# Two hybrid layers of gated convolution, RWKV and latent attention

A Trainium2 kernel in Tile, and a series of changes to it. Each change is traced through the code, then its result is given.

The kernel runs two layers, each of which projects a 256-token input through weight groups in `in_group`, feeds a convolution, an RWKV branch and a latent-attention branch, and combines them in `out_proj`. Each projection in `in_group` and `out_proj` splits its operands into a high and a low part on the scalar and vector engines and adds three matmuls per product into PSUM through `mm3`. The three branches are Python generators that `tick` advances between weight chunks, so their instructions are written in between the projection matmuls, and each waits in `until` for the names in `done`. Tiles come from tagged pools with fixed slot counts such as `N4 = 6`, and Tile derives waits from the order in which the code writes and reads each tile. Parameters, constants and positions are loaded by `load_constants`, which `load_x` calls once, at `k0 == 8` of the first group.

## The inputs

The reference program's inputs, by name, type and shape:

~~~text
x: float32 [1, 256, 2048]
positions: int32 [1, 256]
w_in: float32 [2, 2048, 6080]
conv_w: float32 [2, 3, 512]
q_norm_g: float32 [2, 512]
w_uq: float32 [2, 512, 1536]
kv_norm_g: float32 [2, 256]
w_ukv: float32 [2, 256, 2048]
rwkv_mu: float32 [2, 1664]
rwkv_w0: float32 [2, 512]
rwkv_w2: float32 [2, 64, 512]
rwkv_a0: float32 [2, 512]
rwkv_a2: float32 [2, 64, 512]
rwkv_k_k: float32 [2, 512]
rwkv_k_a: float32 [2, 512]
rwkv_r_k: float32 [2, 8, 64]
rwkv_gn_g: float32 [2, 512]
rwkv_gn_b: float32 [2, 512]
w_out: float32 [2, 2048, 2048]
ln_g: float32 [2, 2048]
ln_b: float32 [2, 2048]
~~~

## The kernel

This version passes the check below. Parts that the changes do not touch are left out, as marked.

~~~python
import math
from contextlib import ExitStack
import numpy as np
import concourse.bass as bass
import concourse.tile as tile
from concourse import mybir
from concourse._compat import with_exitstack
F32 = mybir.dt.float32
F32R = mybir.dt.float32r
I32 = mybir.dt.int32
AF = mybir.ActivationFunctionType
ALU = mybir.AluOpType
AX = mybir.AxisListType
P = 128
D = 2048
S = 256
L = 2
NKC = D // P
N4 = 6
NC4 = 5
AHEAD = 1500
WARM = 8
N8 = 9
HEADS = 8
ALPHA = float((2 * L) ** 0.25)
SCALE = float(192.0 ** -0.5)
KAPPA = float(math.exp(-0.5))
LN_EPS = 1e-5
RMS_EPS = 1e-6
GN_EPS = 64e-5
C_CB, C_CC, C_CH, C_CG = 0, 512, 1024, 1536
C_CQ, C_CKV, C_KPE, C_MG = 2048, 2560, 2816, 2880
C_R = 3904
C_WD = C_R + 512
C_K = C_WD + 64
C_V = C_K + 512
C_AD = C_V + 512
C_RG = C_AD + 64
Q_CONV, Q_QG, Q_KVG, Q_MUR, Q_MUWA, Q_MUK, Q_MUV = 0, 12, 16, 18, 22, 23, 27
Q_W0, Q_A0, Q_KK, Q_KA, Q_RK, Q_GNG, Q_GNB, Q_LNG, Q_LNB = 31, 35, 39, 43, 47, 51, 55, 59, 75
NQ = 91
K_ID, K_BONE, K_ONE, K_GM, K_CM, K_IF, K_SG, K_W = 0, 128, 256, 384, 512, 896, 897, 898
GROUPS = ["k", "r", "a", "v", "cc", "ch", "cb", "cg", "cq", "rg", "mg0", "mg1"]
COLS = {
# ... lines 45 to 49 left out
def constants():
    c = np.zeros((P, K_W), np.float32)
    i = np.arange(P)
    c[:, K_ID:K_ID + P] = np.eye(P)
    c[:, K_BONE:K_BONE + P] = (i[:, None] // 64) == (i[None, :] // 64)
    c[:, K_ONE:K_ONE + P] = 1.0
    s, t = i[:, None] % 64, np.arange(64)[None, :]
    c[:, K_GM:K_GM + 64] = s < t
    c[:, K_GM + 64:K_GM + 128] = s <= t
    caus = np.where(i[None, :] <= i[:, None], 0.0, -1e30)
    c[:, K_CM:K_CM + 128] = caus
    c[:, K_CM + 256:K_CM + 384] = caus
# ... lines 62 to 64 left out
    e = np.broadcast_to(np.eye(32, dtype=np.float32).reshape(1, 1024), (64, 1024))
    return c, e
def lay_out(inp):
    inp = {k: np.asarray(v) for k, v in inp.items()}
    idx = np.concatenate([np.arange(c, c + w) for g in GROUPS for c, w in COLS[g]])
    w = inp["w_in"][:, :, idx].reshape(L, NKC, P, len(GROUPS), 512)
    o = {"x": inp["x"], "positions": inp["positions"]}
    o["xT"] = inp["x"][0].T.reshape(NKC, P, S).transpose(1, 0, 2)
    o["w_in"] = w.transpose(0, 3, 2, 1, 4)
    o["w_out"] = inp["w_out"].reshape(L, NKC, P, 4, 512).transpose(0, 3, 2, 1, 4)
    q = inp["w_uq"].reshape(L, 4, P, 4, 2, 192)
# ... lines 76 to 82 left out
    o["par"] = np.concatenate([r.reshape(L, -1, P) for r in rows], 1).transpose(2, 0, 1)
    o["wa"] = np.concatenate([inp["rwkv_w2"], inp["rwkv_a2"]], 1)
    o["gb"] = np.stack([inp["ln_g"], inp["ln_b"]], 1)
    o["cst"], o["eye32"] = constants()
    return {k: np.ascontiguousarray(v) for k, v in o.items()}
@with_exitstack
def hybrid_layers(ctx: ExitStack, tc: tile.TileContext, x, positions, xT, w_in, w_out, w_uq, w_ukv, par, wa_in, gb_in,
                  cst, eye32, out, taps=None, depth=L):
    nc = tc.nc
    taps = taps or {}
    PSUM = bass.MemoryType.PSUM
    cp = ctx.enter_context(tc.tile_pool(name="cp", bufs=1))
    pp = ctx.enter_context(tc.tile_pool(name="pp", bufs=4, space=PSUM))
    pm = ctx.enter_context(tc.tile_pool(name="pm", bufs=4, space=PSUM))
    wr = ctx.enter_context(tc.tile_pool(name="wr", bufs=3))
    wh = ctx.enter_context(tc.tile_pool(name="wh", bufs=4))
    sl = ctx.enter_context(tc.tile_pool(name="sl", bufs=1))
    sm = ctx.enter_context(tc.tile_pool(name="sm", bufs=2))
    dr = ctx.enter_context(tc.tile_pool(name="dr", bufs=1, space=bass.MemoryType.DRAM))
    V, A, G, T = nc.vector, nc.scalar, nc.gpsimd, nc.tensor
    def tap(name, ap):
        if name in taps:
            nc.sync.dma_start(taps[name], ap)
    def after(inst, earlier):
        tc.add_manual_dep(inst.ins, earlier.ins.name,
                          mybir.DependencyInfo(mybir.DependencyClass.NoSync, mybir.DependencyReason.DATA),
                          reason="loads no earlier than needed")
    cs = cp.tile([P, K_W], F32, tag="cs", name="cs")
    ident = cs[:, K_ID:K_ID + P]
    bones = cs[:, K_BONE:K_BONE + P]
    ones = cs[:, K_ONE:K_ONE + P]
    gmask = cs[:, K_GM:K_GM + P]
    pars = cp.tile([P, L, NQ], F32, tag="pars", name="pars")
    posi = sm.tile([P, S], I32, tag="rs", name="posi", bufs=2)
    def load_constants(x):
        G.tensor_copy(pars[0:1, 0, 0:1], x[0:1, 0:1])
        nc.gpsimd.dma_start(pars, par)
        nc.gpsimd.dma_start(cs, cst)
        nc.gpsimd.dma_start(posi, positions[0:1, :].to_broadcast([P, S]))
    def slot(tag, name, shape=(P, 4, S), bufs=1, dt=F32):
        return sl.tile(list(shape), dt, tag=tag, name=name, bufs=bufs)
    def s4(name, shape=(P, 4, S), dt=F32):
        return slot("s4", name, shape, N4, dt)
    def c4(name, shape=(P, 4, S), dt=F32):
        return slot("c4", name, shape, NC4, dt)
    def s8(name, shape=(P, 8, S), dt=F32):
        return slot("s8", name, shape, N8, dt)
    def pair(name):
        return s8(name, (P, 2, 4, S), F32R)
    hl = lambda tiles, kc: (tiles[kc // 4][:, 0, kc % 4, :], tiles[kc // 4][:, 1, kc % 4, :])
    hl2 = lambda tiles, kc: (tiles[kc // 4][:, 0, kc % 4:kc % 4 + 2, :], tiles[kc // 4][:, 1, kc % 4:kc % 4 + 2, :])
    def split_in(hi, lo, src):
        A.copy(hi, src)
        V.tensor_tensor(lo, src, hi.bitcast(F32), ALU.subtract)
    xres = x
    xs = [pair(f"x0_{g}") for g in range(4)]
    STEPS = [(0, 1), (1, 1), (2, 2), (4, 2), (6, 2), (8, 4), (12, 4)]
    def load_x(k0, n):
        xt = c4(f"xt0_{k0}", (P, n, S))
        (nc.gpsimd if k0 else nc.sync).dma_start(xt, xT[:, k0:k0 + n, :])
        with tc.high_priority():
            for j in range(0, n, 2):
                m = min(2, n)
                t, at = xs[(k0 + j) // 4], (k0 + j) % 4
                split_in(t[:, 0, at:at + m, :], t[:, 1, at:at + m, :], xt[:, j:j + m, :])
        if k0 == 8:
            load_constants(xt[:, 0, :])
    def warm_up():
        z = s4("zero", (P, 512))
        V.memset(z, 0.0)
        zr = s4("zeror", (P, 512), F32R)
        V.tensor_copy(zr, z)
        pz = pm.tile([P, 512], F32, tag="m", name="pzero")
        for i in range(WARM):
            T.matmul(pz, zr[:, 0:P], zr, start=True, stop=True)
    def load_params(l):
        pq = pars[:, l, :]
        pc = cp.tile([P, 29], F32, tag=f"pc{l}", name=f"pc{l}")
        V.tensor_scalar(pc[:, 0:13], pq[:, Q_MUR:Q_MUR + 13], -1.0, 1.0, ALU.mult, ALU.add)
        V.tensor_scalar(pc[:, 13:21], pq[:, Q_W0:Q_W0 + 8], 0.5, None, ALU.mult)
        V.tensor_scalar(pc[:, 21:25], pq[:, Q_KA:Q_KA + 4], 0.5, None, ALU.mult)
        V.tensor_scalar(pc[:, 25:29], pq[:, Q_KA:Q_KA + 4], -0.5, 1.0, ALU.mult, ALU.add)
        col = lambda j: pq[:, j:j + 1] if j < NQ else pc[:, j - NQ:j - NQ + 1]
        return dict(col=col, om=NQ - Q_MUR, hw=NQ + 13, ha=NQ + 17, hk=NQ + 21, ok=NQ + 25)
    cosT = cp.tile([P, S], F32, tag="cosT", name="cosT")
    sinT = cp.tile([P, S], F32, tag="sinT", name="sinT")
    def rope_tables():
        ang = sm.tile([P, S], F32, tag="rt", name="ang")
        nn = sm.tile([P, S], F32, tag="rt", name="nn")
        V.tensor_copy(ang, posi)
        V.tensor_scalar(ang, ang, cs[:, K_IF:K_IF + 1], None, ALU.mult)
        magic = 12582912.0
        V.tensor_scalar(nn, ang, float(np.float32(1.0 / (2 * math.pi))), magic, ALU.mult, ALU.add)
        V.tensor_scalar(nn, nn, magic, None, ALU.subtract)
        c1 = 6.28125
        c2 = float(np.float32(np.round((2 * math.pi - c1) * 2 ** 20) / 2 ** 20))
        c3 = float(np.float32(2 * math.pi - c1 - c2))
        for c in (c1, c2, c3):
            V.scalar_tensor_tensor(ang, nn, -c, ang, ALU.mult, ALU.add)
        lim = 3.1415925
        V.tensor_scalar(ang, ang, lim, -lim, ALU.min, ALU.max)
        A.activation(sinT, ang, AF.Sin, scale=cs[:, K_SG:K_SG + 1])
        V.scalar_tensor_tensor(nn, ang, -1.0, ang, ALU.mult, ALU.min)
        V.tensor_scalar(nn, nn, math.pi / 2, None, ALU.add)
        A.activation(cosT, nn, AF.Sin)
    running, done = [], set()
    def run(gen):
        running.append(gen)
    def tick(n=1):
        for _ in range(n):
            for g in list(running):
                if next(g, "end") == "end":
                    running.remove(g)
    def until(name):
        while name not in done:
            yield
    def finish(name):
        while name not in done:
            assert running
            tick()
    def split_w(raw, name):
        nk, n = raw.shape[1:]
        k = 1024 // n if n == 256 else 2
        hi = wh.tile([P, k, 1024 // k], F32R, tag="hi", name=f"hi_{name}")
        lo = wh.tile([P, k, 1024 // k], F32R, tag="lo", name=f"lo_{name}")
        with tc.high_priority(AHEAD):
            A.copy(hi[:, 0:nk, 0:n], raw)
            V.tensor_tensor(lo[:, 0:nk, 0:n], raw, hi[:, 0:nk, 0:n].bitcast(F32), ALU.subtract)
        return hi, lo
    def rsqrt(dst, src, scale, ep, shape, name):
        v = sm.tile([P] + shape, F32, tag="nv", name=f"nv_{name}", bufs=1)
        w = sm.tile([P] + shape, F32, tag="rt", name=f"nw_{name}")
        V.tensor_scalar(v, src, scale, ep, ALU.mult, ALU.add)
        A.activation(dst, v, AF.Abs_reciprocal_sqrt)
        V.tensor_tensor(w, dst, dst, ALU.mult)
        V.scalar_tensor_tensor(w, w, -0.5, v, ALU.mult, ALU.mult)
        V.scalar_tensor_tensor(dst, w, 1.5, dst, ALU.add, ALU.mult)
    def inv_root(dst, v, shape, name):
        w = sm.tile([P] + shape, F32, tag="nr", name=f"nr_{name}")
        V.tensor_scalar(dst.bitcast(I32), v.bitcast(I32), -0.5, float(0x5F3759DF), ALU.mult, ALU.add)
        for _ in range(3):
            V.tensor_tensor(w, dst, dst, ALU.mult)
            V.scalar_tensor_tensor(w, w, -0.5, v, ALU.mult, ALU.mult)
            V.scalar_tensor_tensor(dst, w, 1.5, dst, ALU.add, ALU.mult)
    def mm3(o, lh, ll, rh, rl, first, last):
        T.matmul(o, lh, rh, start=first, stop=False, skip_group_check=True)
        T.matmul(o, lh, rl, start=False, stop=False, skip_group_check=True)
        T.matmul(o, ll, rh, start=False, stop=last, skip_group_check=True)
    def weights(src, n, k0, nk, name, raw=None):
        if raw is None:
            raw = wr.tile([P, 4, n] if n < 512 else [P, 4, 512], F32, tag="raw", name=f"w_{name}")
        nc.sync.dma_start(raw[:, 0:nk], src[:, k0:k0 + nk, :])
        d = 4 if n == 256 else 2
        return [(k0 + k, split_w(raw[:, k:min(k + d, nk)], f"{name}_{k}")) for k in range(0, nk, d)]
    def in_group(l, xs, name):
        ps = [pp.tile([P, 2, S], F32, tag="acc", name=f"u_{name}{l}_{i}") for i in range(2)]
        first = l == 0 and name == GROUPS[0]
        if first:
            warm_up()
        for k0, step in STEPS if first else [(k, 4) for k in (0, 4, 8, 12)]:
            raw = None
            if first:
                load_x(k0, step)
                raw = s4(f"w_first{k0}", (P, step, 512)) if step < 4 else None
            for k2, (hi, lo) in weights(w_in[l, GROUPS.index(name)], 512, k0, step, f"{name}{l}_{k0}", raw):
                for kc in range(k2, min(k2 + 2, k0 + step)):
                    k = kc - k2
                    for b in range(4):
                        mm3(ps[b // 2][:, b % 2, :], hi[:, k, b * P:(b + 1) * P], lo[:, k, b * P:(b + 1) * P],
                            *hl(xs, kc), kc == 0 and b % 2 == 0, kc == NKC - 1)
                if not (first and k0 < 2):
                    tick()
        return [ps[0][:, 0, :], ps[0][:, 1, :], ps[1][:, 0, :], ps[1][:, 1, :]], ps
    def gate(ps2, name):
        th = sm.tile([P, 2, S], F32, tag="b2", name=f"th_{name}", bufs=3)
        with tc.high_priority(AHEAD):
            A.activation(th, ps2, AF.Tanh, scale=0.5)
        sg = sm.tile([P, 2, S], F32, tag="b2", name=f"sg_{name}", bufs=3)
        with tc.high_priority(AHEAD):
            V.scalar_tensor_tensor(sg, th, 1.0, ps2, ALU.add, ALU.mult)
        return sg
    UNITS = [(h, c) for c in range(4) for h in range(HEADS)]
    def shift_mix(pq, dst, u, mcol):
        col = pq["col"]
        with tc.high_priority(AHEAD):
            A.activation(dst, u, AF.Identity, scale=col(mcol + pq["om"]))
            V.scalar_tensor_tensor(dst[:, 1:S], u[:, 0:S - 1], col(mcol), dst[:, 1:S], ALU.mult, ALU.add)
    chunks = lambda a: a.rearrange("p (c t) -> p c t", t=64)
    halves = [slice(0, 64), slice(64, 128)]
    def rwkv(l, pq, u, t):
        yield from until(f"k{l}")
        yield from rwkv_k(l, pq, t, u["k"][0])
        yield from until(f"r{l}")
        yield from rwkv_r(l, pq, t, u["r"][0])
        yield from until(f"a{l}")
        yield from rwkv_decay(l, pq, t, u["a"][0][0])
        yield from rwkv_scale(l, pq, t)
        yield from rwkv_products(l, t)
        inv = rwkv_inverse(l, t)
        while f"v{l}" not in done:
            next(inv)
            yield
        yield from rwkv_v(l, pq, t, u["v"][0])
        fill = rwkv_pairs(l, t)
        while True:
            a, b = next(inv, "end"), next(fill, "end")
            if a == b == "end":
                break
            yield
        yield from rwkv_chain(l, t)
        done.add(f"chain{l}")
        yield from rwkv_norm(l, pq, t)
        yield from until(f"rg{l}")
        yield from rwkv_gate(l, t, u["rg"][1])
    def rwkv_k(l, pq, st, uk):
        col = pq["col"]
        kx, ksq, kkn, rn = s4(f"kx{l}"), s4(f"ksq{l}"), s4(f"kkn{l}"), s4(f"rn{l}")
        for b in range(4):
            shift_mix(pq, kx[:, b, :], uk[b], Q_MUK + b)
            if b % 2:
                yield
        for b in range(4):
            A.activation(kkn[:, b, :], kx[:, b, :], AF.Identity, scale=col(Q_KK + b))
            A.activation(ksq[:, b, :], kkn[:, b, :], AF.Square)
            if b % 2:
                yield
        for b2 in range(2):
            pn = pm.tile([P, 2, S], F32, tag="m", name=f"pn{l}_{b2}")
            T.matmul(pn, bones, ksq[:, 2 * b2:2 * b2 + 2, :], start=True, stop=True)
            V.tensor_scalar(ksq[:, 2 * b2:2 * b2 + 2, :], pn, 1e-24, None, ALU.max)
        yield
        A.activation(rn, ksq, AF.Abs_reciprocal_sqrt)
        V.tensor_tensor(ksq, ksq, rn, ALU.mult)
        V.scalar_tensor_tensor(ksq, ksq, -0.5, rn, ALU.mult, ALU.mult)
        yield
        V.scalar_tensor_tensor(rn, ksq, 1.5, rn, ALU.add, ALU.mult)
        V.tensor_tensor(kkn, kkn, rn, ALU.mult)
        st.update(kx=kx, kkn=kkn)
    def rwkv_r(l, pq, st, ur):
        rx = s4(f"rx{l}")
        for b in range(4):
            shift_mix(pq, rx[:, b, :], ur[b], Q_MUR + b)
            if b % 2:
                yield
        st["rx"] = rx
    def rwkv_decay(l, pq, st, us):
        col = pq["col"]
        wa = sm.tile([P, 512], F32, tag="b2", name=f"wa{l}", bufs=3)
        nc.gpsimd.dma_start(wa, wa_in[l])
        wa_x = sm.tile([P, S], F32, tag="rs", name=f"wax{l}", bufs=2)
        shift_mix(pq, wa_x, us, Q_MUWA)
        A.activation(wa_x[0:64, :], wa_x[0:64, :], AF.Tanh)
        cuma = s8(f"cuma{l}", (P, 4, 4, 96))
        cumb = s8(f"cumb{l}", (P, 4, 4, 96))
        V.memset(cuma[:, :, :, 0:32], 0.0)
        V.memset(cumb[:, :, :, 0:32], 0.0)
        tha = s4(f"tha{l}")
        yield
        for b in range(4):
            pw = pm.tile([P, S], F32, tag="m", name=f"pw{l}_{b}")
            T.matmul(pw, wa[0:64, b * P:(b + 1) * P], wa_x[0:64, :], start=True, stop=True)
            A.activation(cuma[:, b, :, 32:96], pw.rearrange("p (c t) -> p c t", c=4), AF.Tanh,
                         scale=0.5, bias=col(pq["hw"] + b))
            pa = pm.tile([P, S], F32, tag="m", name=f"pa{l}_{b}")
            T.matmul(pa, wa[64:128, b * P:(b + 1) * P], wa_x[64:128, :], start=True, stop=True)
            A.activation(tha[:, b, :], pa, AF.Tanh, scale=0.5, bias=col(pq["ha"] + b))
            if b % 2:
                yield
        ca = cuma.rearrange("p b c t -> p (b c) t")
        cb = cumb.rearrange("p b c t -> p (b c) t")
        V.tensor_scalar(ca[:, :, 32:96], ca[:, :, 32:96], 0.5, 0.5, ALU.mult, ALU.add)
        for d in (1, 2, 4, 8, 16, 32):
            V.tensor_tensor(cb[:, :, 32:96], ca[:, :, 32:96], ca[:, :, 32 - d:96 - d], ALU.add)
            ca, cb = cb, ca
            yield
        pe = slot("pe", f"pe{l}", (P, 16, 65))
        V.memset(pe[:, :, 0:1], 1.0)
        A.activation(pe[:, :, 1:65], ca[:, :, 32:96], AF.Exp, scale=-KAPPA)
        pinv = s4(f"pinv{l}")
        A.activation(pinv.rearrange("p b (c t) -> p (b c) t", t=64), ca[:, :, 32:96], AF.Exp, scale=KAPPA)
        st.update(pe=pe, pinv=pinv, tha=tha)
        yield
    def rwkv_scale(l, pq, st):
        col = pq["col"]
        kx, kkn, rx, tha, pe, pinv = (st[k] for k in ("kx", "kkn", "rx", "tha", "pe", "pinv"))
        kp = s4(f"kp{l}")
        for b in range(4):
            A.activation(kp[:, b, :], tha[:, b, :], AF.Identity, scale=col(pq["hk"] + b), bias=col(pq["ok"] + b))
# ... lines 371 to 393 left out
    def rwkv_v(l, pq, st, uv):
# ... lines 395 to 401 left out
        for b2 in range(2):
            pb = pm.tile([P, 2, S], F32, tag="m", name=f"pb{l}_{b2}")
# ... lines 404 to 407 left out
    def rwkv_products(l, st):
        ar, bk = st["ar"], st["bk"]
        gs = [s8(f"gs{l}_{i}", (P, 2, HEADS, P)) for i in range(2)]
        for c in range(4):
            cc = slice(c * 64, (c + 1) * 64)
            for par in range(2):
                r = halves[par]
                pg = pm.tile([P, 4, P], F32, tag="m", name=f"pg{l}_{c}_{par}")
# ... lines 416 to 425 left out
    def rwkv_inverse(l, st):
        gs = st["gs"]
        bd = dr.tile([64, 32, 32], F32, tag=f"bd{l}", name=f"bd{l}")
# ... lines 429 to 443 left out
        for j in range(31, 0, -1):
            w = 32 - j
            tm = sm.tile([64, j, w], F32, tag="rt", name=f"tm{l}_{j}")
# ... lines 447 to 453 left out
        xd = dr.tile([64, 32, 32], F32, tag=f"xd{l}", name=f"xd{l}")
        nc.sync.dma_start(xd, xi)
        xq = s4(f"xq{l}", (P, 4, 4, 64))
        xt1 = sm.tile([P, 4, 4, 32], F32, tag="s", name=f"xt1{l}")
# ... lines 458 to 471 left out
        zs = sm.tile([P, 16, 32], F32, tag="pts", name=f"zs{l}")
        for par in range(2):
            a0_, b0_ = par * 64, par * 64 + 32
            pz = pm.tile([P, 16, 32], F32, tag="m", name=f"pz{l}_{par}")
# ... lines 476 to 481 left out
        for par in range(2):
            a0_, b0_ = par * 64, par * 64 + 32
            px = pm.tile([P, 16, 32], F32, tag="m", name=f"px{l}_{par}")
# ... lines 485 to 491 left out
    def rwkv_pairs(l, st):
# ... lines 493 to 495 left out
        for b2 in range(2):
            for par in range(2):
                r = halves[par]
                pk = pm.tile([P, 2, 4, 64], F32, tag="m", name=f"pk{l}_{b2}_{par}")
# ... lines 500 to 506 left out
        for b2 in range(2):
            for par in range(2):
                r, o = halves[par], halves[1 - par]
                pv = pm.tile([P, 2, 4, 64], F32, tag="m", name=f"pv{l}_{b2}_{par}")
# ... lines 511 to 519 left out
        for c2 in range(2):
            pq_ = pm.tile([P, 2, 4, 64], F32, tag="m", name=f"pq{l}_{c2}")
# ... lines 522 to 532 left out
    def rwkv_chain(l, st):
# ... lines 534 to 537 left out
        def out(c, state):
            cc = slice(c * 64, (c + 1) * 64)
            yr = halves[c % 2]
            for par in range(2):
                py = pm.tile([P, 4, 64], F32, tag="m", name=f"py{l}_{c}_{par}")
                for b in range(4):
                    h = 2 * b + par
                    T.matmul(py[yr, b, :], gs[c // 2][:, c % 2, h, 64:128], uvt[:, c, h, :], start=True, stop=state is None)
                    if state is not None:
                        T.matmul(py[yr, b, :], ar[rs[par], b, 1, cc], state[rs[par], b, :], start=False, stop=True)
                A.copy(y[:, c // 2].rearrange("p (b q) t -> p b q t", q=2)[yr, :, par, :], py[yr])
        for c in range(4):
            cc = slice(c * 64, (c + 1) * 64)
            if state is None:
                rhs = qs[:, 0]
            else:
                pr_ = pm.tile([P, 4, 64], F32, tag="m", name=f"prh{l}_{c}")
                for b in range(4):
                    for par in range(2):
                        T.matmul(pr_[rs[par], b, :], ar[rs[par], b, 0, cc], state[rs[par], b, :], start=True, stop=True)
                rhs = slot("rhs", f"rhs{l}_{c}", (P, 4, 64), 2)
                V.tensor_tensor(rhs, pr_, qs[:, c], ALU.add)
                yield
            pu = pm.tile([P, 4, 64], F32, tag="m", name=f"pu{l}_{c}")
            for b in range(4):
                for par in range(2):
                    T.matmul(pu[rs[par], b, :], xq[rs[par], c, b, :], rhs[rs[par], b, :], start=True, stop=True)
            for par in range(2):
                dst = uvt[:, c].rearrange("p (b q) t -> p b q t", q=2)[rs[par], :, par, :]
                if par == 0:
                    V.tensor_copy(dst, pu[rs[par]])
                else:
                    A.copy(dst, pu[rs[par]])
            yield
            if c < 3:
                pst = pm.tile([P, 4, 64], F32, tag="m", name=f"pst{l}_{c}")
                for b in range(4):
                    for par in range(2):
                        h = 2 * b + par
                        T.matmul(pst[rs[par], b, :], bkt[:, c, h, :], uvt[:, c, h, :], start=True, stop=True)
                new = slot("st", f"st{l}_{c}", (P, 4, 64), 2)
                pc_ = pe[:, c::4, 64:65].to_broadcast([P, 4, 64])
                if state is None:
                    V.tensor_tensor(new, pst, pc_, ALU.mult)
                else:
                    V.tensor_tensor(new, pst, state, ALU.add)
                    V.tensor_tensor(new, new, pc_, ALU.mult)
                out(c, state)
                state = new
                yield
            else:
                out(c, state)
                yield
        st["y"] = y
    def rwkv_norm(l, pq, st):
# ... lines 593 to 595 left out
        mean = sm.tile([P, 16], F32, tag="gm", name=f"gm{l}")
        V.tensor_reduce(mean, yf, AX.X, ALU.add)
        V.tensor_scalar(mean, mean, 1.0 / 64, None, ALU.mult)
        V.tensor_tensor(yf, yf, mean.unsqueeze(2).to_broadcast([P, 16, 64]), ALU.subtract)
        sq = s4(f"gsq{l}", (P, 16, 64))
        A.activation(sq, yf, AF.Square)
        yield
        var = sm.tile([P, 16], F32, tag="gv", name=f"gv{l}")
        V.tensor_reduce(var, sq, AX.X, ALU.add)
        rs_ = sm.tile([P, 16], F32, tag="grs", name=f"grs{l}", bufs=1)
        V.tensor_scalar(var, var, 1.0 / 64, GN_EPS, ALU.mult, ALU.add)
        inv_root(rs_, var, [16], f"g{l}")
        yield
        V.tensor_tensor(yf, yf, rs_.unsqueeze(2).to_broadcast([P, 16, 64]), ALU.mult)
        yield
        yy = s4(f"yy{l}")
        for b2 in range(2):
            pt = pm.tile([P, 2, S], F32, tag="m", name=f"pt{l}_{b2}")
            for bb in range(2):
                b = b2 * 2 + bb
                for a in range(2):
                    T.transpose(pt[:, bb, a * P:(a + 1) * P],
                                y[:, a, 2 * b:2 * b + 2, :].rearrange("p h t -> p (h t)"), ident)
            for bb in range(2):
                b = b2 * 2 + bb
                A.activation(yy[:, b, :], pt[:, bb, :], AF.Identity, scale=col(Q_GNG + b), bias=col(Q_GNB + b))
            bs = slice(b2 * 2, b2 * 2 + 2)
            V.tensor_tensor(yy[:, bs, :], yy[:, bs, :], bon[:, bs, :], ALU.add)
            yield
        st["yy"] = yy
    def rwkv_gate(l, st, urg):
        yy = st["yy"]
        st["mr"] = pair(f"mr{l}")
        for b2 in range(2):
            bs = slice(b2 * 2, b2 * 2 + 2)
            sg = gate(urg[b2], f"rg{l}_{b2}")
            V.scalar_tensor_tensor(yy[:, bs, :], sg, 0.5, yy[:, bs, :], ALU.mult, ALU.mult)
            split_in(*hl2([st["mr"]], b2 * 2), yy[:, bs, :])
            yield
    def latent(l, pq, u, t):
        col = pq["col"]
        yield from until(f"a{l}")
        t["kpe"] = slot("kpe", f"kpe{l}", (P, S))
        with tc.high_priority(AHEAD):
            rope(t["kpe"], u["a"][0][1], f"k{l}")
        kv = squares(l, "kv", [u["a"][1][1]], 2)
        yield from until(f"cq{l}")
        q = squares(l, "q", u["cq"][1], 4)
        yield
        t["hl"] = yield from rms(l, "kv", *kv, 2, Q_KVG, col)
        t["hlq"] = yield from rms(l, "q", *q, 4, Q_QG, col)
        done.update((f"kvn{l}", f"qn{l}"))
        yield from until(f"uq{l}")
        yield from mla_attend(l, t)
        for half in range(2):
            yield from until(f"mg{half}{l}")
            yield from mla_gate(l, t, half, u[f"mg{half}"][1])
        done.add(f"ma{l}")
    def squares(l, name, us, nb):
        c = c4(f"c{name}{l}", (P, nb, S))
        sqs = []
        with tc.high_priority(AHEAD):
            for i, u in enumerate(us):
                sq = sm.tile([P, 2, S], F32, tag="b2", name=f"s{name}{l}_{i}", bufs=3)
# ... lines 660 to 664 left out
        rs_ = sm.tile([P, S], F32, tag="rs", name=f"sum{name}{l}", bufs=2)
        V.tensor_tensor(rs_, sqs[0][:, 0, :], sqs[0][:, 1, :], ALU.add)
        return c, rs_
    def rms(l, name, c, rs_, nb, gcol, col):
        pr_ = pm.tile([P, S], F32, tag="m", name=f"prs{name}{l}")
# ... lines 670 to 684 left out
    def rope(dst, ps, name):
        tmp = sm.tile([P, S], F32, tag="rt", name=f"rt_{name}")
        V.tensor_tensor(dst, ps, cosT, ALU.mult)
        for q in range(4):
            o = slice(q * 32, q * 32 + 32)
            i = slice((q ^ 1) * 32, (q ^ 1) * 32 + 32)
            V.tensor_tensor(tmp[o, :], ps[i, :], sinT[o, :], ALU.mult)
        V.tensor_tensor(dst, dst, tmp, ALU.add)
    def mla_kv(l, st):
# ... lines 694 to 696 left out
        for h2 in range(4):
            (_, (whi, wlo)), = weights(w_ukv[l, h2], 512, 0, 2, f"ukv{l}_{h2}")
            pk = pp.tile([P, 2, S], F32, tag="acc", name=f"pkn{l}_{h2}")
            pv = pp.tile([P, 2, S], F32, tag="acc", name=f"pvt{l}_{h2}")
# ... lines 701 to 715 left out
    def mla_q(l, st):
# ... lines 717 to 719 left out
        for g in range(4):
            raws = [hl_ for _, hl_ in weights(w_uq[l, g], 384, 0, 4, f"uq{l}_{g}")]
            pn = pp.tile([P, 2, S], F32, tag="acc", name=f"pqn{l}_{g}")
            pe_ = pp.tile([P, S], F32, tag="acc", name=f"pqp{l}_{g}")
# ... lines 724 to 735 left out
    def mla_attend(l, st):
# ... lines 737 to 739 left out
        def scores(h):
            r = halves[h % 2]
            ps = pm.tile([P, 384], F32, tag="m", name=f"sc{l}_{h}")
# ... lines 743 to 745 left out
            s = sm.tile([P, 384], F32, tag="s", name=f"s{l}_{h}")
            mx = sm.tile([P, 6], F32, tag="mx", name=f"mx{l}_{h}")
# ... lines 748 to 758 left out
        def turn(h):
            s = live[h]
            pt = pm.tile([P, 3, P], F32, tag="m", name=f"ptr{l}_{h}")
            for i in range(3):
                T.transpose(pt[:, i, :], s[:, i * P:i * P + P], ident)
            pts = sm.tile([P, 3, P], F32, tag="pts", name=f"pts{l}_{h}")
            A.copy(pts, pt)
            live[h] = pts
        def values(h):
            pts = live.pop(h)
            po = pm.tile([P, S], F32, tag="m", name=f"po{l}_{h}")
            T.matmul(po[:, P:S], vt[:, 1, h, :], pts[:, 2, :], start=True, stop=False, skip_group_check=True)
            T.matmul(po, vt[:, 0, h, :], pts[:, 0:2, :], start=False, stop=True, skip_group_check=True)
            A.copy(qn[:, h, :], po)
# ... lines 773 to 781 left out
    def mla_gate(l, st, half, umg):
        ot = st["ot"]
        m = st[f"ma{half}"] = pair(f"ma{l}_{half}")
        for i in range(2):
            sg = gate(umg[i], f"mg{l}_{half}_{i}")
            h0 = half * 4 + i * 2
            y = ot[:, h0:h0 + 2, :]
            st["mark"] = V.scalar_tensor_tensor(y, sg, 0.5, y, ALU.mult, ALU.mult)
            split_in(*hl2([m], i * 2), y)
            yield
    def conv(l, pq, u, t):
        col = pq["col"]
        yield from until(f"cc{l}")
        x = c4(f"cu{l}")
        with tc.high_priority(AHEAD):
            for i in range(2):
                A.copy(x[:, 2 * i:2 * i + 2, :], u["cc"][1][i])
        yield from until(f"ch{l}")
        with tc.high_priority(AHEAD):
            for i in range(2):
                V.tensor_tensor(x[:, 2 * i:2 * i + 2, :], u["ch"][1][i], x[:, 2 * i:2 * i + 2, :], ALU.mult)
        yield
        y = c4(f"cy{l}")
        for b in range(4):
            A.activation(y[:, b, :], x[:, b, :], AF.Identity, scale=col(Q_CONV + 8 + b))
            for d in (1, 2):
                V.scalar_tensor_tensor(y[:, b, d:S], x[:, b, 0:S - d], col(Q_CONV + 8 - 4 * d + b), y[:, b, d:S],
                                       ALU.mult, ALU.add)
            if b % 2:
                yield
        yield from until(f"cb{l}")
        with tc.high_priority(AHEAD):
            for i in range(2):
                V.tensor_tensor(y[:, 2 * i:2 * i + 2, :], u["cb"][1][i], y[:, 2 * i:2 * i + 2, :], ALU.mult)
        yield from until(f"cg{l}")
        for i in range(2):
            sg = gate(u["cg"][1][i], f"cg{l}_{i}")
            v = y[:, 2 * i:2 * i + 2, :]
            V.scalar_tensor_tensor(v, sg, 0.5, v, ALU.mult, ALU.mult)
            yield
        yield from until(f"chain{l}")
        m = t["mc"] = pair(f"mc{l}")
        for i in range(2):
            split_in(*hl2([m], 2 * i), y[:, 2 * i:2 * i + 2, :])
            yield
    def out_proj(l, ms, xres, last, mark):
        zs, gbs = [], []
        stats = sm.tile([P, 2, 5, 6], F32, tag="bst", name=f"bst{l}")
        mv = sm.tile([P, 2, 2], F32, tag="mv", name=f"mv{l}")
        rstd = sm.tile([P, 2], F32, tag="rstd", name=f"rstd{l}")
        xs = None if last else [pair(f"x{l + 1}_{g}") for g in range(4)]
        xn = out if last else dr.tile([1, S, D], F32, tag=f"x{l}", name=f"xres{l}")
        col = params[l]["col"]
        def add(po, g, at, n, h, i):
            z = zs[g][:, h, at:at + n]
            V.scalar_tensor_tensor(z, z, ALPHA, po, ALU.mult, ALU.add)
            V.bn_stats(stats[:, h, i, :], z)
        def rows(g):
            return xn[0, :, g * 512:(g + 1) * 512].rearrange("(h p) c -> p h c", p=P)
        def norm(h):
            with tc.high_priority(2 * AHEAD):
# ... lines 843 to 845 left out
                for g in range(4):
# ... lines 847 to 853 left out
                    for j0, nj in ([(0, 2), (2, 2)] if g == 0 else [(0, 4)]):
                        pt = pm.tile([P, nj, P], F32, tag="m", name=f"xt{l}_{h}_{g}_{j0}")
                        xf = sm.tile([P, nj, P], F32, tag="b2", name=f"xf{l}_{h}_{g}_{j0}", bufs=3)
                        for j in range(nj):
                            T.transpose(pt[:, j, :], z[:, (j0 + j) * P:(j0 + j + 1) * P], ident)
                        for j in range(nj):
                            kc = g * 4 + j0 + j
                            A.activation(xf[:, j, :], pt[:, j, :], AF.Identity, scale=col(Q_LNG + kc), bias=col(Q_LNB + kc))
                        hi, lo = (xs[g][:, i, j0:j0 + nj, h * P:(h + 1) * P] for i in range(2))
                        V.tensor_copy(hi, xf)
                        V.tensor_tensor(lo, xf, hi.bitcast(F32), ALU.subtract)
        order = [0, 12, 4, 8]
        for g in range(4):
            xr = c4(f"xr{l}_{g}", (P, 2, 512))
            after(nc.scalar.dma_start(xr, xres[0, :, g * 512:(g + 1) * 512].rearrange("(h p) c -> p h c", p=P)), mark)
            zs.append(xr)
            gb = s4(f"gb{l}_{g}", (P, 2, 512))
            after(nc.scalar.dma_start(gb, gb_in[l:l + 1, :, g * 512:(g + 1) * 512].to_broadcast([P, 2, 512])), mark)
            gbs.append(gb)
            for at, n in ([(0, 512)] if g < 3 else [(0, 256), (256, 256)]):
                split = at > 0
                po = [pp.tile([P, n], F32, tag="acc", name=f"po{l}_{g}_{at}_{h}") for h in range(2)]
                ws = []
                for k0 in order:
                    ws += weights(w_out[l, g][:, :, at:at + n], n, k0, 4, f"wo{l}_{g}_{at}_{k0}")
                    if split:
                        continue
                    for k2, (whi, wlo) in ws:
                        for kc in range(k2, k2 + whi.shape[1]):
                            mh, ml = hl(ms, kc)
                            for h in range(2):
                                t = slice(h * P, h * P + P)
                                mm3(po[h], mh[:, t], ml[:, t], whi[:, kc - k2, 0:n], wlo[:, kc - k2, 0:n],
                                    kc == order[0], kc == order[-1] + 3)
                    ws = []
                for h in range(2):
                    if split:
                        t = slice(h * P, h * P + P)
                        for k2, (whi, wlo) in ws:
                            for kc in range(k2, k2 + whi.shape[1]):
                                mh, ml = hl(ms, kc)
                                mm3(po[h], mh[:, t], ml[:, t], whi[:, kc - k2, 0:n], wlo[:, kc - k2, 0:n],
                                    kc == order[0], kc == order[-1] + 3)
                    add(po[h], g, at, n, h, g + (at > 0))
                    if split:
                        norm(h)
        if not last:
            for g in range(4):
                for h in range(2):
                    G.tensor_tensor(zs[g][:, h, :], zs[g][:, h, :], gbs[g][:, 0, :], ALU.mult)
                    G.tensor_tensor(zs[g][:, h, :], zs[g][:, h, :], gbs[g][:, 1, :], ALU.add)
                nc.gpsimd.dma_start(rows(g), zs[g])
        return xn, xs
    if taps.get("free"):
        print("free SBUF", tile.free_sbuf_bytes_per_partition(tc))
    params = []
    for l in range(depth):
        u, t = {}, {}
        def grp(name):
            u[name] = in_group(l, xs, name)
            done.add(f"{name}{l}")
            tick()
        for name in ("k", "r", "a", "v", "cq", "cc", "ch", "cb", "cg"):
            grp(name)
            if name == "k":
                params.append(load_params(l))
                run(rwkv(l, params[l], u, t))
                run(latent(l, params[l], u, t))
                run(conv(l, params[l], u, t))
                tick()
            if l == 0 and name == "k":
                rope_tables()
        finish(f"kvn{l}")
        mla_kv(l, t)
        finish(f"qn{l}")
        mla_q(l, t)
# ... lines 930 to 934 left out
_INS = ["x", "positions", "xT", "w_in", "w_out", "w_uq", "w_ukv", "par", "wa", "gb", "cst", "eye32"]
def kernel(**inputs):
    import concourse.bacc as bacc
    from concourse.bass_utils import run_bass_kernel_spmd
    nc = bacc.Bacc("TRN2", target_bir_lowering=False, num_devices=1)
    arrays, args = {}, []
    laid = lay_out(inputs)
    for name in _INS:
        a = laid[name]
        arrays[f"in_{name}_dram"] = a
        args.append(nc.dram_tensor(f"in_{name}_dram", a.shape, mybir.dt.from_np(a.dtype), kind="ExternalInput").ap())
    args.append(nc.dram_tensor("out_0_dram", (1, S, D), F32, kind="ExternalOutput").ap())
    with tile.TileContext(nc, schedule_with_timeline_sim=True) as tc:
        hybrid_layers(tc, *args)
    r = run_bass_kernel_spmd(nc, [arrays], core_ids=[0])
    return r.results[0]["out_0_dram"]
~~~

## The check

Each version is built for the chip and then run in the instruction-level simulator with its race detector on. The run must end, and the outputs must be finite and agree with the reference within bounds. A version can fail by a data race (a PSUM bank conflict among them), a semaphore race, a deadlock, NaN or inf, wrong values, a read of memory that it has not written, or a refusal by the build. The simulator fills memory that was never written with NaN and refuses most reads of bytes that still belong to an earlier tile. Tile gives a tile its slot at its first write; tiles of one tag take their slots in the order in which the code first writes them, while other ready work may be reordered; a deadlock over slots is found when the kernel is built.

## Change 1, to the kernel above

~~~diff
--- before.py
+++ after.py
@@ -913,14 +913,14 @@
             u[name] = in_group(l, xs, name)
             done.add(f"{name}{l}")
             tick()
+        if l == 0:
+            pars_loaded = True
+        params.append(load_params(l))
+        run(rwkv(l, params[l], u, t))
+        run(latent(l, params[l], u, t))
+        run(conv(l, params[l], u, t))
         for name in ("k", "r", "a", "v", "cq", "cc", "ch", "cb", "cg"):
             grp(name)
-            if name == "k":
-                params.append(load_params(l))
-                run(rwkv(l, params[l], u, t))
-                run(latent(l, params[l], u, t))
-                run(conv(l, params[l], u, t))
-                tick()
             if l == 0 and name == "k":
                 rope_tables()
         finish(f"kvn{l}")
~~~

The calls to `load_params`, `rwkv`, `latent` and `conv` move ahead of the group loop, the extra tick after group `k` goes, and an unused flag is added. Two things are to be checked: whether every part of `pars` that `load_params(0)` reads is written before that read, and whether the generators started early touch no `u` entry before its group's name is in `done`.

`load_params(0)` now stands before the first `grp`. Its first instruction, `V.tensor_scalar(pc[:, 0:13], pq[:, Q_MUR:Q_MUR + 13], -1.0, 1.0, ALU.mult, ALU.add)`, reads columns 18 to 30 of `pars[:, 0, :]`. The writers of `pars` are `G.tensor_copy(pars[0:1, 0, 0:1], x[0:1, 0:1])` and `nc.gpsimd.dma_start(pars, par)`, both in `load_constants`. That function is called under `if k0 == 8:` in `load_x`, at the sixth entry of `STEPS`, inside group `k`.

Dependences follow code order. At the four reads of `load_params` no write of `pars` exists, so none of them waits for a load; the later load of `pars` is ordered behind the reads instead. `pars_loaded = True` is a Python name and orders nothing.

The generators are harmless: `run` only appends, the ticks of group `k` stop in `until` for `k0`, `a0` and `cc0`, and `grp` assigns `u[name]` before `done.add`. The first place breaks: `pc0` is computed from bytes of `pars` that nothing has written.

Verdict: it reads memory that it has not written, or goes out of bounds.

Result: the version read memory that it had not written, or went out of bounds.

~~~text
RuntimeError: Attempt to read data for sbuf tensor pars_79 (id: 7) accessed memory that's uninitialized
~~~

## Change 2, to the kernel above

This one passes the check and is taken as given; a later change starts from it.

~~~diff
--- before.py
+++ after.py
@@ -19,7 +19,6 @@
 N4 = 6
 NC4 = 5
 AHEAD = 1500
-WARM = 8
 N8 = 9
 HEADS = 8
 ALPHA = float((2 * L) ** 0.25)
@@ -108,6 +107,7 @@
                           mybir.DependencyInfo(mybir.DependencyClass.NoSync, mybir.DependencyReason.DATA),
                           reason="loads no earlier than needed")
     cs = cp.tile([P, K_W], F32, tag="cs", name="cs")
+    first_cs = nc.gpsimd.dma_start(cs, cst)
     ident = cs[:, K_ID:K_ID + P]
     bones = cs[:, K_BONE:K_BONE + P]
     ones = cs[:, K_ONE:K_ONE + P]
@@ -145,16 +145,8 @@
                 m = min(2, n)
                 t, at = xs[(k0 + j) // 4], (k0 + j) % 4
                 split_in(t[:, 0, at:at + m, :], t[:, 1, at:at + m, :], xt[:, j:j + m, :])
-        if k0 == 8:
-            load_constants(xt[:, 0, :])
-    def warm_up():
-        z = s4("zero", (P, 512))
-        V.memset(z, 0.0)
-        zr = s4("zeror", (P, 512), F32R)
-        V.tensor_copy(zr, z)
-        pz = pm.tile([P, 512], F32, tag="m", name="pzero")
-        for i in range(WARM):
-            T.matmul(pz, zr[:, 0:P], zr, start=True, stop=True)
+    pars = cp.tile([P, L, NQ], F32, tag="pars", name="pars")
+    first_par = nc.gpsimd.dma_start(pars, par)
     def load_params(l):
         pq = pars[:, l, :]
         pc = cp.tile([P, 29], F32, tag=f"pc{l}", name=f"pc{l}")
@@ -164,6 +156,8 @@
         V.tensor_scalar(pc[:, 25:29], pq[:, Q_KA:Q_KA + 4], -0.5, 1.0, ALU.mult, ALU.add)
         col = lambda j: pq[:, j:j + 1] if j < NQ else pc[:, j - NQ:j - NQ + 1]
         return dict(col=col, om=NQ - Q_MUR, hw=NQ + 13, ha=NQ + 17, hk=NQ + 21, ok=NQ + 25)
+    posi = sm.tile([P, S], I32, tag="rs", name="posi", bufs=2)
+    first_pos = nc.gpsimd.dma_start(posi, positions[0:1, :].to_broadcast([P, S]))
     cosT = cp.tile([P, S], F32, tag="cosT", name="cosT")
     sinT = cp.tile([P, S], F32, tag="sinT", name="sinT")
     def rope_tables():
@@ -213,7 +207,8 @@
         v = sm.tile([P] + shape, F32, tag="nv", name=f"nv_{name}", bufs=1)
         w = sm.tile([P] + shape, F32, tag="rt", name=f"nw_{name}")
         V.tensor_scalar(v, src, scale, ep, ALU.mult, ALU.add)
-        A.activation(dst, v, AF.Abs_reciprocal_sqrt)
+        A.activation(dst, v, AF.Sqrt)
+        V.reciprocal(dst, dst)
         V.tensor_tensor(w, dst, dst, ALU.mult)
         V.scalar_tensor_tensor(w, w, -0.5, v, ALU.mult, ALU.mult)
         V.scalar_tensor_tensor(dst, w, 1.5, dst, ALU.add, ALU.mult)
@@ -225,31 +220,31 @@
             V.scalar_tensor_tensor(w, w, -0.5, v, ALU.mult, ALU.mult)
             V.scalar_tensor_tensor(dst, w, 1.5, dst, ALU.add, ALU.mult)
     def mm3(o, lh, ll, rh, rl, first, last):
-        T.matmul(o, lh, rh, start=first, stop=False, skip_group_check=True)
+        m = T.matmul(o, lh, rh, start=first, stop=False, skip_group_check=True)
         T.matmul(o, lh, rl, start=False, stop=False, skip_group_check=True)
         T.matmul(o, ll, rh, start=False, stop=last, skip_group_check=True)
-    def weights(src, n, k0, nk, name, raw=None):
-        if raw is None:
-            raw = wr.tile([P, 4, n] if n < 512 else [P, 4, 512], F32, tag="raw", name=f"w_{name}")
+        return m
+    def weights(src, n, k0, nk, name):
+        raw = wr.tile([P, 4, n] if n < 512 else [P, 4, 512], F32, tag="raw", name=f"w_{name}")
         nc.sync.dma_start(raw[:, 0:nk], src[:, k0:k0 + nk, :])
         d = 4 if n == 256 else 2
         return [(k0 + k, split_w(raw[:, k:min(k + d, nk)], f"{name}_{k}")) for k in range(0, nk, d)]
     def in_group(l, xs, name):
         ps = [pp.tile([P, 2, S], F32, tag="acc", name=f"u_{name}{l}_{i}") for i in range(2)]
         first = l == 0 and name == GROUPS[0]
-        if first:
-            warm_up()
-        for k0, step in STEPS if first else [(k, 4) for k in (0, 4, 8, 12)]:
-            raw = None
+        steps = [(0, 1), (1, 1), (2, 2)] + [(k, 4) for k in (4, 8, 12)] if first else [(k, 4) for k in (0, 4, 8, 12)]
+        for k0, step in steps:
             if first:
                 load_x(k0, step)
-                raw = s4(f"w_first{k0}", (P, step, 512)) if step < 4 else None
-            for k2, (hi, lo) in weights(w_in[l, GROUPS.index(name)], 512, k0, step, f"{name}{l}_{k0}", raw):
+            for k2, (hi, lo) in weights(w_in[l, GROUPS.index(name)], 512, k0, step, f"{name}{l}_{k0}"):
                 for kc in range(k2, min(k2 + 2, k0 + step)):
                     k = kc - k2
                     for b in range(4):
-                        mm3(ps[b // 2][:, b % 2, :], hi[:, k, b * P:(b + 1) * P], lo[:, k, b * P:(b + 1) * P],
+                        m = mm3(ps[b // 2][:, b % 2, :], hi[:, k, b * P:(b + 1) * P], lo[:, k, b * P:(b + 1) * P],
                             *hl(xs, kc), kc == 0 and b % 2 == 0, kc == NKC - 1)
+                        if first and kc == 2 and b == 0:
+                            for d in (first_cs, first_par, first_pos):
+                                after(d, m)
                 if not (first and k0 < 2):
                     tick()
         return [ps[0][:, 0, :], ps[0][:, 1, :], ps[1][:, 0, :], ps[1][:, 1, :]], ps
@@ -328,7 +323,7 @@
     def rwkv_decay(l, pq, st, us):
         col = pq["col"]
         wa = sm.tile([P, 512], F32, tag="b2", name=f"wa{l}", bufs=3)
-        nc.gpsimd.dma_start(wa, wa_in[l])
+        nc.scalar.dma_start(wa, wa_in[l])
         wa_x = sm.tile([P, S], F32, tag="rs", name=f"wax{l}", bufs=2)
         shift_mix(pq, wa_x, us, Q_MUWA)
         A.activation(wa_x[0:64, :], wa_x[0:64, :], AF.Tanh)
@@ -913,14 +908,14 @@
             u[name] = in_group(l, xs, name)
             done.add(f"{name}{l}")
             tick()
+        if l == 0:
+            pars_loaded = True
+        params.append(load_params(l))
+        run(rwkv(l, params[l], u, t))
+        run(latent(l, params[l], u, t))
+        run(conv(l, params[l], u, t))
         for name in ("k", "r", "a", "v", "cq", "cc", "ch", "cb", "cg"):
             grp(name)
-            if name == "k":
-                params.append(load_params(l))
-                run(rwkv(l, params[l], u, t))
-                run(latent(l, params[l], u, t))
-                run(conv(l, params[l], u, t))
-                tick()
             if l == 0 and name == "k":
                 rope_tables()
         finish(f"kvn{l}")
~~~

## Change 3, to the kernel above

~~~diff
--- before.py
+++ after.py
@@ -309,13 +309,11 @@
         for b2 in range(2):
             pn = pm.tile([P, 2, S], F32, tag="m", name=f"pn{l}_{b2}")
             T.matmul(pn, bones, ksq[:, 2 * b2:2 * b2 + 2, :], start=True, stop=True)
-            V.tensor_scalar(ksq[:, 2 * b2:2 * b2 + 2, :], pn, 1e-24, None, ALU.max)
-        yield
-        A.activation(rn, ksq, AF.Abs_reciprocal_sqrt)
-        V.tensor_tensor(ksq, ksq, rn, ALU.mult)
-        V.scalar_tensor_tensor(ksq, ksq, -0.5, rn, ALU.mult, ALU.mult)
-        yield
-        V.scalar_tensor_tensor(rn, ksq, 1.5, rn, ALU.add, ALU.mult)
+            V.tensor_scalar(rn[:, 2 * b2:2 * b2 + 2, :], pn, 1e-24, None, ALU.max)
+        yield
+        A.activation(rn, rn, AF.Sqrt)
+        V.reciprocal(rn, rn)
+        yield
         V.tensor_tensor(kkn, kkn, rn, ALU.mult)
         st.update(kx=kx, kkn=kkn)
     def rwkv_r(l, pq, st, ur):
~~~

In `rwkv_k` the clamped sums go to `rn` instead of `ksq`, and Sqrt plus `reciprocal` in place replace the reciprocal-root activation and its Newton step. Two things are to be checked: whether both halves of `rn` are written, in the `s4` slot order, before Sqrt reads them, and whether `rn` ends as the inverse norm accurately enough for `kkn`.

`shift_mix` writes `kx` first, the next loop writes `kkn` and then `ksq`, and only afterwards does `V.tensor_scalar(rn[:, 2 * b2:2 * b2 + 2, :], pn, 1e-24, None, ALU.max)` write `rn`. That is the first-write order of the kernel it edits, and these four tiles fit in `N4 = 6` slots. For `b2` 0 and 1 the writes cover blocks 0:2 and 2:4, all 4 x 256 columns. `A.activation(rn, rn, AF.Sqrt)` is written after the loop and reads all of `rn`, so it waits for both halves, and `V.reciprocal(rn, rn)` waits for it.

The matmul with `bones` sums the squares over the 64 rows of a head. The clamp keeps the sum at 1e-24 or more, so the root is at least 1e-12 and the reciprocal at most 1e12, finite in fp32. The Trainium skill ("ScalarE: Activation LUTs") measures Sqrt at 58 ULP at most on [1,2), about 7e-6 relative there, and the reciprocal carries that through; the page gives no measurement for sums outside that range. `kkn` is multiplied by the inverse norm, as it should be.

Verdict: it passes the check.

Result: the version passed the check.

## Change 4, on top of change 2

This one passes the check and is taken as given; a later change starts from it.

~~~diff
--- before.py
+++ after.py
@@ -19,6 +19,7 @@
 N4 = 6
 NC4 = 5
 AHEAD = 1500
+WARM = 8
 N8 = 9
 HEADS = 8
 ALPHA = float((2 * L) ** 0.25)
@@ -112,17 +113,10 @@
     bones = cs[:, K_BONE:K_BONE + P]
     ones = cs[:, K_ONE:K_ONE + P]
     gmask = cs[:, K_GM:K_GM + P]
-    pars = cp.tile([P, L, NQ], F32, tag="pars", name="pars")
-    posi = sm.tile([P, S], I32, tag="rs", name="posi", bufs=2)
-    def load_constants(x):
-        G.tensor_copy(pars[0:1, 0, 0:1], x[0:1, 0:1])
-        nc.gpsimd.dma_start(pars, par)
-        nc.gpsimd.dma_start(cs, cst)
-        nc.gpsimd.dma_start(posi, positions[0:1, :].to_broadcast([P, S]))
     def slot(tag, name, shape=(P, 4, S), bufs=1, dt=F32):
         return sl.tile(list(shape), dt, tag=tag, name=name, bufs=bufs)
-    def s4(name, shape=(P, 4, S), dt=F32):
-        return slot("s4", name, shape, N4, dt)
+    def s4(name, shape=(P, 4, S)):
+        return slot("s4", name, shape, N4)
     def c4(name, shape=(P, 4, S), dt=F32):
         return slot("c4", name, shape, NC4, dt)
     def s8(name, shape=(P, 8, S), dt=F32):
@@ -136,10 +130,9 @@
         V.tensor_tensor(lo, src, hi.bitcast(F32), ALU.subtract)
     xres = x
     xs = [pair(f"x0_{g}") for g in range(4)]
-    STEPS = [(0, 1), (1, 1), (2, 2), (4, 2), (6, 2), (8, 4), (12, 4)]
     def load_x(k0, n):
         xt = c4(f"xt0_{k0}", (P, n, S))
-        (nc.gpsimd if k0 else nc.sync).dma_start(xt, xT[:, k0:k0 + n, :])
+        nc.sync.dma_start(xt, xT[:, k0:k0 + n, :])
         with tc.high_priority():
             for j in range(0, n, 2):
                 m = min(2, n)
@@ -304,13 +297,11 @@
         for b2 in range(2):
             pn = pm.tile([P, 2, S], F32, tag="m", name=f"pn{l}_{b2}")
             T.matmul(pn, bones, ksq[:, 2 * b2:2 * b2 + 2, :], start=True, stop=True)
-            V.tensor_scalar(ksq[:, 2 * b2:2 * b2 + 2, :], pn, 1e-24, None, ALU.max)
-        yield
-        A.activation(rn, ksq, AF.Abs_reciprocal_sqrt)
-        V.tensor_tensor(ksq, ksq, rn, ALU.mult)
-        V.scalar_tensor_tensor(ksq, ksq, -0.5, rn, ALU.mult, ALU.mult)
-        yield
-        V.scalar_tensor_tensor(rn, ksq, 1.5, rn, ALU.add, ALU.mult)
+            V.tensor_scalar(rn[:, 2 * b2:2 * b2 + 2, :], pn, 1e-24, None, ALU.max)
+        yield
+        A.activation(rn, rn, AF.Sqrt)
+        V.reciprocal(rn, rn)
+        yield
         V.tensor_tensor(kkn, kkn, rn, ALU.mult)
         st.update(kx=kx, kkn=kkn)
     def rwkv_r(l, pq, st, ur):
~~~

## Change 5, on top of change 4

~~~diff
--- before.py
+++ after.py
@@ -19,7 +19,6 @@
 N4 = 6
 NC4 = 5
 AHEAD = 1500
-WARM = 8
 N8 = 9
 HEADS = 8
 ALPHA = float((2 * L) ** 0.25)
@@ -589,8 +588,7 @@
         var = sm.tile([P, 16], F32, tag="gv", name=f"gv{l}")
         V.tensor_reduce(var, sq, AX.X, ALU.add)
         rs_ = sm.tile([P, 16], F32, tag="grs", name=f"grs{l}", bufs=1)
-        V.tensor_scalar(var, var, 1.0 / 64, GN_EPS, ALU.mult, ALU.add)
-        inv_root(rs_, var, [16], f"g{l}")
+        rsqrt(rs_, var, 1.0 / 64, GN_EPS, [16], f"g{l}")
         yield
         V.tensor_tensor(yf, yf, rs_.unsqueeze(2).to_broadcast([P, 16, 64]), ALU.mult)
         yield
~~~

`rwkv_norm` now calls `rsqrt` on the raw sum `var` in place of a scaling step and `inv_root`, and the unused `WARM` goes. Two things are to be checked: whether `rsqrt` applies the 1/64 and `GN_EPS` once and leaves the inverse root in `rs_`, and whether the `nv` and `rt` slots it takes can always be released by their earlier users.

`V.tensor_reduce(var, sq, AX.X, ALU.add)` leaves 16 sums of 64 squares per partition, and the separate scaling line is gone. `rsqrt` therefore receives raw sums, and its first instruction forms `v` as var/64 + 64e-5, once. Sqrt and `V.reciprocal` go into `dst`, which is `rs_`; since `v` is at least 6.4e-4, the result is below 40. The Trainium skill ("ScalarE: Activation LUTs") measures Sqrt at 58 ULP at most on [1,2), about 7e-6, and the Newton step that follows squares such an error to about 1e-10, below fp32 resolution. `rs_` ends as the inverse root that multiplies `yf`.

`v` takes the single `nv` slot and `w` one of two `rt` slots. `rsqrt` has no `yield`, so every access to both is written before another generator can ask for those tags. `rope` and `rope_tables` likewise finish with their `rt` tiles inside one call. The `tm` tiles are finished too, because `rwkv` drives `inv` to "end" before `rwkv_chain` and `rwkv_norm`. For the `nv` and `rt` tiles in the lines printed, each wait for a slot points to instructions written earlier, so the slots come free.

Verdict: it passes the check.

Result: the version passed the check.

## Change 6, to the kernel above

~~~diff
--- before.py
+++ after.py
@@ -164,6 +164,8 @@
         V.tensor_scalar(pc[:, 25:29], pq[:, Q_KA:Q_KA + 4], -0.5, 1.0, ALU.mult, ALU.add)
         col = lambda j: pq[:, j:j + 1] if j < NQ else pc[:, j - NQ:j - NQ + 1]
         return dict(col=col, om=NQ - Q_MUR, hw=NQ + 13, ha=NQ + 17, hk=NQ + 21, ok=NQ + 25)
+    posi = sm.tile([P, S], I32, tag="rs", name="posi", bufs=2)
+    first_pos = nc.gpsimd.dma_start(posi, positions[0:1, :].to_broadcast([P, S]))
     cosT = cp.tile([P, S], F32, tag="cosT", name="cosT")
     sinT = cp.tile([P, S], F32, tag="sinT", name="sinT")
     def rope_tables():
@@ -237,14 +239,11 @@
     def in_group(l, xs, name):
         ps = [pp.tile([P, 2, S], F32, tag="acc", name=f"u_{name}{l}_{i}") for i in range(2)]
         first = l == 0 and name == GROUPS[0]
-        if first:
-            warm_up()
-        for k0, step in STEPS if first else [(k, 4) for k in (0, 4, 8, 12)]:
-            raw = None
+        steps = [(0, 1), (1, 1), (2, 2)] + [(k, 4) for k in (4, 8, 12)] if first else [(k, 4) for k in (0, 4, 8, 12)]
+        for k0, step in steps:
             if first:
                 load_x(k0, step)
-                raw = s4(f"w_first{k0}", (P, step, 512)) if step < 4 else None
-            for k2, (hi, lo) in weights(w_in[l, GROUPS.index(name)], 512, k0, step, f"{name}{l}_{k0}", raw):
+            for k2, (hi, lo) in weights(w_in[l, GROUPS.index(name)], 512, k0, step, f"{name}{l}_{k0}"):
                 for kc in range(k2, min(k2 + 2, k0 + step)):
                     k = kc - k2
                     for b in range(4):
@@ -913,14 +912,14 @@
             u[name] = in_group(l, xs, name)
             done.add(f"{name}{l}")
             tick()
+        if l == 0:
+            pars_loaded = True
+        params.append(load_params(l))
+        run(rwkv(l, params[l], u, t))
+        run(latent(l, params[l], u, t))
+        run(conv(l, params[l], u, t))
         for name in ("k", "r", "a", "v", "cq", "cc", "ch", "cb", "cg"):
             grp(name)
-            if name == "k":
-                params.append(load_params(l))
-                run(rwkv(l, params[l], u, t))
-                run(latent(l, params[l], u, t))
-                run(conv(l, params[l], u, t))
-                tick()
             if l == 0 and name == "k":
                 rope_tables()
         finish(f"kvn{l}")
~~~

`posi` is declared again and loaded early, the first group uses fewer steps without warm-up or separate raw tiles, and `load_params` and the generators start before group `k`. Two things are to be checked: whether `posi`, loaded also by `load_constants`, is complete and ordered when `rope_tables` reads it, and whether `pars` is written before `load_params(0)` reads it.

`posi` is a local name bound twice, and `load_constants` looks it up when it is called, after the second binding. Both `first_pos` and the load in `load_constants` therefore write the second tile, with the same positions. The first tile is never written and takes no slot. Tile orders the second write behind the first, and `rope_tables`, called after `grp("k")`, reads behind both. The shortened `steps` still holds (8, 4), so that call happens. This place holds.

`pars` has no early load. Its writers remain `G.tensor_copy(pars[0:1, 0, 0:1], x[0:1, 0:1])` and `nc.gpsimd.dma_start(pars, par)` in `load_constants`, reached at the fifth of six steps inside group `k`. `params.append(load_params(l))` now precedes the group loop. Its first instruction reads `pq[:, Q_MUR:Q_MUR + 13]`, columns 18 to 30 of layer 0, when no write of `pars` stands earlier in the code. No edge holds it for the load; the load is ordered behind it. The read meets memory never written, so `pc0` would come from bytes that nothing has set.

Verdict: it reads memory that it has not written, or goes out of bounds.

Result: the version read memory that it had not written, or went out of bounds.

~~~text
RuntimeError: Attempt to read data for sbuf tensor pars_79 (id: 7) accessed memory that's uninitialized
~~~
